# A change to a kernel

A Trainium2 kernel in Tile. Each change is traced through the code before it is run; then its result is given, and at the end why.

## The inputs

From the reference program:

~~~python
D_MODEL = 1024
BATCH = 1
SEQ = 1024
DEPTH = 1
DEC_BATCH = 8
DEC_SEQ = 4
PAST_LEN = 1024
PAGE_SIZE = 128
D_CONV = D_MODEL
CONV_WIDTH = 3
HEAD_DIM = 64
HEADS_PER_GROUP = 8
DILATED_GROUPS = ((128, 1), (512, 4), (2048, 16))
N_GROUPS = 3
D_ATT = HEADS_PER_GROUP * HEAD_DIM
D_QKV = N_GROUPS * D_ATT
D_FF = 4 * D_MODEL
N_BUCKETS = 32
MAX_DISTANCE = 2048
BLOCK = 128
N_MOD = 6
RMS_EPS = 1e-6
ATT_SCALE = HEAD_DIM ** -0.5
PROJ_SIZES = (D_CONV, D_CONV, D_CONV, D_QKV, D_QKV, D_QKV, D_MODEL, D_MODEL)
D_PROJ = 3 * D_CONV + 3 * D_QKV + 2 * D_MODEL
kernel_name = "gated_conv_dilated_swa_hybrid_step"
_drawn_inputs = setup_inputs
def setup_inputs(seed: int = 0) -> dict:
    key = jax.random.key(seed)
    ks = jax.random.split(key, 32)
    f32 = jnp.float32
    def nrm(k, shape, scale=1.0):
        return jax.random.normal(k, shape, f32) * scale
    wb = [min(w, PAST_LEN) for (w, _) in DILATED_GROUPS]
    kv = lambda kk, n: nrm(kk, (DEPTH, DEC_BATCH, n, HEADS_PER_GROUP, HEAD_DIM))
    return {
        "x_prompt": nrm(ks[0], (BATCH, SEQ, D_MODEL)),
        "x_sample": nrm(ks[1], (DEC_BATCH, DEC_SEQ, D_MODEL)),
        "c_prompt": nrm(ks[2], (BATCH, D_MODEL)),
        "c_sample": nrm(ks[3], (DEC_BATCH, D_MODEL)),
        "state_conv": nrm(ks[4], (DEPTH, DEC_BATCH, CONV_WIDTH - 1, D_CONV)),
        "cache_k1": kv(ks[5], wb[0]),
        "cache_v1": kv(ks[6], wb[0]),
        "cache_k2": kv(ks[7], wb[1]),
        "cache_v2": kv(ks[8], wb[1]),
        "cache_k3": kv(ks[9], wb[2]),
        "cache_v3": kv(ks[10], wb[2]),
        "rel_bias": nrm(ks[11], (N_BUCKETS, N_GROUPS * HEADS_PER_GROUP), 0.5),
        "norm1_g": 1.0 + nrm(ks[12], (DEPTH, D_MODEL), 0.02),
        "norm2_g": 1.0 + nrm(ks[13], (DEPTH, D_MODEL), 0.02),
        "w_ada": nrm(ks[14], (DEPTH, D_MODEL, N_MOD * D_MODEL), 0.5 * D_MODEL ** -0.5),
        "b_ada": nrm(ks[15], (DEPTH, N_MOD * D_MODEL), 0.02),
        "w_in": nrm(ks[16], (DEPTH, D_MODEL, D_PROJ), D_MODEL ** -0.5),
        "conv_w": nrm(ks[17], (DEPTH, CONV_WIDTH, D_CONV), CONV_WIDTH ** -0.5),
        "q_norm_g": 1.0 + nrm(ks[18], (DEPTH, HEAD_DIM), 0.02),
        "k_norm_g": 1.0 + nrm(ks[19], (DEPTH, HEAD_DIM), 0.02),
        "w_conv_out": nrm(ks[20], (DEPTH, D_CONV, D_MODEL), D_CONV ** -0.5),
        "w_attn_out": nrm(ks[21], (DEPTH, D_ATT, D_MODEL), D_ATT ** -0.5),
        "w_o": nrm(ks[22], (DEPTH, D_MODEL, D_MODEL), D_MODEL ** -0.5),
        "w_mlp_in": nrm(ks[23], (DEPTH, D_MODEL, D_FF), D_MODEL ** -0.5),
        "w_mlp_out": nrm(ks[24], (DEPTH, D_FF, D_MODEL), D_FF ** -0.5),
    }
def setup_inputs(seed=0):
    import zlib
    import numpy as np
    out = dict(_drawn_inputs(seed))
    spreads = {}
    factors = {'rel_bias': 5.202, 'norm2_g': 6.183, 'q_norm_g': 26.903, 'k_norm_g': 7.802}
    for name, (base, spread) in spreads.items():
        noise = np.random.default_rng([zlib.crc32(name.encode()), seed]).standard_normal(out[name].shape)
        drawn = base * np.exp(spread * noise) if base else spread * noise
        out[name] = __import__('jax').numpy.asarray(drawn.astype(out[name].dtype))
    for name, factor in factors.items():
        out[name] = (out[name] * factor).astype(out[name].dtype)
    return out
~~~

## The kernel

This version passes the check below. Parts that the changes do not touch are left out, as marked.

~~~python
from collections import deque
from contextlib import ExitStack
import numpy as np
import concourse.bass as bass
import concourse.tile as tile
from concourse import mybir
F32 = mybir.dt.float32
F32R = mybir.dt.float32r
AF = mybir.ActivationFunctionType
ALU = mybir.AluOpType
AX = mybir.AxisListType
PSUM = bass.MemoryType.PSUM
DRAM = bass.MemoryType.DRAM
P = 128
T = 1056
NP = 1024
CH = 352
NCH = 3
KD = 8
NPC2 = NP - 2 * CH
H = 264
NPH = NP - 3 * H
N0, N1, N2 = P, 512, 256
ORDER = (1, 2, 0)
NB = 8
NT = 4
HD = 64
EPS = 1e-6
NEG = -1.0e30
LOW = -3.0e38
RW = 383
DIL = (1, 4, 16)
NBLK = 8
NG = 4
NPG, NHF = 34, 5
class Trunk:
    def __init__(self, ctx, tc, t):
        self.tc, self.nc, self.t = tc, tc.nc, t
        pool = lambda **kw: ctx.enter_context(tc.tile_pool(**kw))
        self.cp = pool(name="const", bufs=1)
        self.pg = pool(name="pages", bufs=NPG)
# ... lines 42 to 45 left out
        self.dp = pool(name="scratch", bufs=1, space=DRAM)
        self.bg = deque()
        self.paced = [deque(), deque()]
        self.pause = [0, 0]
# ... lines 50 to 59 left out
    def page(self, name, shape=(P, T), dt=F32):
        return self.pg.tile(list(shape), dt, name=name, tag="pg")
    def half(self, name, shape=(P, 512), dt=F32):
        return self.pg.tile(list(shape), dt, name=name, tag="hf", bufs=NHF)
    def chunk(self, name, shape=(P, CH), dt=F32):
        return self.ck.tile(list(shape), dt, name=name, tag="ck")
    def bank(self, tag):
        tag = {"ada": "s"}.get(tag, tag)
        bufs = {"g": 3, "s": 2}.get(tag, 1)
        return self.pp.tile([P, 512], F32, name="ps_" + tag, tag="ps_" + tag, bufs=bufs)
    def evac(self, out, in_):
        n = 1
        for d in in_.shape[1:]:
            n *= d
        a, d = 0.2 + n / 1120.0, 0.12 + n / 960.0
        if self.act_load + a <= self.dve_load + d:
            self.act_load += a
            self.nc.scalar.copy(out, in_)
        else:
            self.dve_load += d
            self.nc.vector.tensor_copy(out, in_)
    def turn(self, out, in_, ident):
        self.nc.tensor.transpose(out, in_, ident)
    def slot(self):
        due = [f for n, f in self.later if n <= 1]
        self.later = [(n - 1, f) for n, f in self.later if n > 1]
        for f in due:
            f()
        self.credit = min(self.credit + self.rate, 2 * self.rate) if self.bg else 0.0
        before = self.credit
        while self.bg and self.credit > 0:
            try:
                cost = next(self.bg[0])
                if cost is None:
                    break
                self.credit -= cost
            except StopIteration:
                self.bg.popleft()
        self.work = max(0.0, self.work - (before - self.credit))
        for i, lane in enumerate(self.paced):
            self.pause[i] = self.pause[i] - 1 if lane else 0
            while lane and self.pause[i] <= 0:
                try:
                    self.pause[i] += next(lane[0])
                except StopIteration:
                    lane.popleft()
    def flush_later(self):
        while self.later:
            due = [f for n, f in self.later if n <= 1]
            self.later = [(n - 1, f) for n, f in self.later if n > 1]
            for f in due:
                f()
    def need(self, key):
        while key not in self.ready:
            try:
                next(self.bg[0])
            except StopIteration:
                self.bg.popleft()
    def flush_paced(self):
        for lane in self.paced:
            while lane:
                for _ in lane.popleft():
                    pass
    def flush_bg(self):
        while self.bg:
            for _ in self.bg.popleft():
                pass
    def split(self, hi, lo, src, n, hi_on="act", lo_on="dve"):
        nc = self.nc
        if hi_on == "act":
            nc.scalar.copy(hi, src)
        else:
            nc.vector.tensor_copy(hi, src)
        eng = nc.vector if lo_on == "dve" else nc.gpsimd
        eng.tensor_tensor(out=lo, in0=src, in1=hi.bitcast(F32), op=ALU.subtract)
    def wtile(self, name, dt=F32):
        return self.wp.tile([P, 1024], dt, name=name, tag="w", bufs=8)
    def plan_weights(self, srcs):
        self.srcs = srcs
        self.raw, self.wt = {}, {}
        self.nload = self.nprep = 0
        self.prods = deque()
        self.stream = self.products()
        self.nprod = 0
    def load_to(self, i):
        while self.nload <= min(i, len(self.srcs) - 1):
            ws = []
            for src in self.srcs[self.nload]:
                w = self.wtile("wraw")
                self.nc.sync.dma_start(out=w, in_=src)
                ws.append(w)
            self.raw[self.nload] = ws
            self.nload += 1
    def prep_to(self, i, lazy=False):
        while self.nprep <= min(i, len(self.srcs) - 1):
            if len(self.srcs[self.nprep]) == 2:
                return
            self.load_to(self.nprep)
            (w,) = self.raw.pop(self.nprep)
            hi, lo = self.wtile("whi", F32R), self.wtile("wlo", F32R)
            for s in (slice(0, 512), slice(512, 1024)):
                self.nc.scalar.copy(hi[:, s], w[:, s])
            def low(hi=hi, lo=lo, w=w):
                for s in (slice(0, 512), slice(512, 1024)):
                    self.nc.vector.tensor_tensor(out=lo[:, s], in0=w[:, s], in1=hi[:, s].bitcast(F32), op=ALU.subtract)
            if lazy:
                self.later.append((1, low))
            else:
                low()
            del w
            self.wt[self.nprep] = (hi, lo)
            self.nprep += 1
            n = self.nprep
            if n < len(self.srcs) and len(self.srcs[n]) == 1:
                n += 1
            if n < len(self.srcs) and len(self.srcs[n]) == 1:
                self.load_to(n)
    def products(self):
        nc = self.nc
        for i, e in enumerate(self.srcs):
            if len(e) != 2:
                continue
            self.load_to(i)
            r1, r2 = self.raw.pop(i)
            self.nprep = i + 1
            a11, a12, a21, a22 = r1[:, 0:512], r1[:, 512:1024], r2[:, 0:512], r2[:, 512:1024]
            def prod(src):
                w = self.wtile("wprod", F32R)
                self.split(w[:, 0:512], w[:, 512:1024], src, 512)
                self.prods.append(w)
# ... lines 190 to 192 left out
            s1 = self.wtile("ws1")[:, 0:512]
            nc.gpsimd.tensor_tensor(out=s1, in0=a21, in1=a22, op=ALU.add)
            nc.gpsimd.tensor_tensor(out=a21, in0=a11, in1=a21, op=ALU.subtract)
            nc.gpsimd.tensor_tensor(out=a11, in0=s1, in1=a11, op=ALU.subtract)
            nc.gpsimd.tensor_tensor(out=a12, in0=a12, in1=a11, op=ALU.subtract)
            yield
            for a in (s1, a11, a21, a22, a12):
                prod(a)
                yield
    def products_to(self, n):
        while self.nprod < n:
            self.nprod += 1
            next(self.stream, None)
    def pair_job(self, i, fin, after=None):
        nc = self.nc
# ... lines 208 to 210 left out
        for n in range(7):
# ... lines 212 to 215 left out
            if n == 5:
                self.prep_to(i + 1)
            self.products_to(min(n0 + n + 3, self.last_prod))
            w = self.prods.popleft()
            if n == 2:
                self.need("T")
            for p in range(2):
# ... lines 223 to 237 left out
                elif n == 3:
                    nc.vector.tensor_tensor(out=s[p], in0=s[p], in1=ps, op=ALU.add)
                    nc.gpsimd.tensor_tensor(out=z[p], in0=z[p], in1=s[p], op=ALU.add)
                elif n == 4:
                    fin(1, 1, p, z[p], ps, ALU.add, False)
                    nc.vector.tensor_tensor(out=s[p], in0=s[p], in1=ps, op=ALU.add)
                elif n == 5:
                    fin(1, 0, p, s[p], ps, ALU.subtract, True)
                else:
                    fin(0, 1, p, z[p], ps, ALU.add, True)
                self.slot()
            del w
            if after is not None:
                after(n)
    def plain_tiles(self, base, key, consume):
        pre = min(3, NG)
        order = [(i, ch) for ch in range(NCH) for i in range(pre)] + [(i, ch) for i in range(pre, NG) for ch in range(NCH)]
        for i, ch in order:
# ... lines 256 to 258 left out
            self.gemm(ps[:, :CH], self.wt[base + i], range(KD), [(self.xh[k][:, s], self.xl[k][:, s]) for k in range(KD)])
            consume(i, ch, ps)
            if i == NG - 1:
                self.products_to(7 * self.npair + 1 + ch)
            if i < pre:
                if ch == 0:
                    self.prep_to(base + min(i + 1, pre - 1))
                elif ch == 2 and i:
                    self.prep_to(base + min(i + 2, NG - 1))
            elif ch == 0:
                self.prep_to(base + min(i + 1, NG - 1))
            if i == NG - 2 and ch == 2:
                self.load_to(base + NG)
            if ch == 2:
                self.wt.pop(base + i)
            self.slot()
    def operand(self, n, k, p):
        if 2 <= n <= 5:
            i, t = ((0, 0), (1, 1), (0, 1), (1, 0))[n - 2]
            h, l = self.tt[k][i]
            c0 = p * 2 * H + t * H
            if len(h) == 2:
                return h[p][:, t * H:(t + 1) * H], l[p][:, t * H:(t + 1) * H]
            return h[0][:, c0:c0 + H], l[0][:, c0:c0 + H]
        c0 = p * 2 * H + (H if n == 6 else 0)
        k += 4 if n else 0
        return self.xh[k][:, c0:c0 + H], self.xl[k][:, c0:c0 + H]
    def sums(self):
        nc = self.nc
        self.tt = {}
        for k in range(4):
            x = self.xp[k], self.xp[k + 4]
            (b11, b12), (b21, b22) = ([v.rearrange("p (a t n) -> p a t n", a=2, t=2)[:, :, i] for i in range(2)] for v in x)
            nc.vector.tensor_tensor(out=b11, in0=b12, in1=b11, op=ALU.subtract)
            nc.gpsimd.tensor_tensor(out=b12, in0=b22, in1=b12, op=ALU.subtract)
            yield 300
            nc.vector.tensor_tensor(out=b22, in0=b22, in1=b11, op=ALU.subtract)
            yield 300
            nc.gpsimd.tensor_tensor(out=b21, in0=b22, in1=b21, op=ALU.subtract)
            yield 300
            tt = []
            for i, v in enumerate(x):
                w = 2 * H if k == 3 and i == 0 else T
                h, l = [], []
                for c in range(0, T, w):
                    for d, n in ((h, "th"), (l, "tl")):
                        d.append(self.page(n, dt=F32R) if w == T else self.half(n, (P, w), F32R))
                    nc.scalar.copy(h[-1], v[:, c:c + w])
                yield 300
                for j, c in enumerate(range(0, T, w)):
                    nc.vector.tensor_tensor(out=l[j], in0=v[:, c:c + w], in1=h[j].bitcast(F32), op=ALU.subtract)
                tt.append((h, l))
                yield 300
            self.tt[k] = tt
            self.xp[k] = self.xp[k + 4] = None
        self.ready.add("T")
    def gemm(self, ps, w, blocks, ops, mid=None):
        hi, lo = w
        seq = []
        for b, (xh, xl) in zip(blocks, ops):
            s = slice(b * P, (b + 1) * P)
            seq += [(hi[:, s], xh), (hi[:, s], xl), (lo[:, s], xh)]
        n = len(seq)
        for i, (a, x) in enumerate(seq):
            if i == n // 2 and n > 12:
                self.slot()
                if mid is not None:
                    mid()
            self.nc.tensor.matmul(ps, a, x, start=(i == 0), stop=(i == n - 1))
    def sumsq_mm(self, ss, ones, sqh, sql, start, stop):
        self.nc.tensor.matmul(ss, ones, sqh, start=start, stop=False)
        self.nc.tensor.matmul(ss, ones, sql, start=False, stop=stop)
    def neg_rstd(self, out, ss, tmp, r0, eps_ap, eps):
        self.rstd_a(ss, tmp, r0, eps_ap)
        self.rstd_b(out, ss, tmp, r0, eps)
    def rstd_a(self, ss, tmp, r0, eps_ap):
        nc = self.nc
        nc.scalar.activation(tmp, ss, AF.Ln, bias=eps_ap)
        nc.scalar.activation(r0, tmp, AF.Exp, scale=-0.5)
        nc.scalar.activation(tmp, r0, AF.Square, scale=float(0.5 ** 0.5))
    def rstd_b(self, out, ss, tmp, r0, eps):
        nc = self.nc
        nc.vector.scalar_tensor_tensor(out=tmp, in0=ss, scalar=eps, in1=tmp, op0=ALU.add, op1=ALU.mult)
        nc.vector.scalar_tensor_tensor(out=out, in0=tmp, scalar=1.5, in1=r0, op0=ALU.subtract, op1=ALU.mult)
    def modulate(self, c, src, r, mul_t, add_t, out, y):
        nc = self.nc
        n = NPC2 if c == 2 else CH
        for step in range(KD + 3):
            k = step - 3
            if 0 <= k:
                hi, lo = out(k)
                eng = nc.gpsimd if k % 2 else nc.vector
                eng.tensor_tensor(out=lo, in0=y(k), in1=hi.bitcast(F32), op=ALU.subtract)
            k = step - 2
            if 0 <= k < KD:
                nc.scalar.copy(out(k)[0], y(k))
            k = step - 1
            if 0 <= k < KD:
                w = y(k)
# ... lines 358 to 361 left out
                if c == 2:
                    v = w[:, n:CH].rearrange("p (b t) -> p b t", t=NT)
                    for tt, op in ((mul_t, ALU.mult), (add_t, ALU.add)):
                        nc.vector.tensor_tensor(
                            out=v, in0=v, in1=tt[:, k, 1:9].unsqueeze(2).to_broadcast([P, NB, NT]), op=op)
            k = step
            if k < KD and r is not None:
                nc.vector.tensor_tensor(out=y(k), in0=src(k), in1=r, op=ALU.mult)
            yield
    def start(self):
        nc, t = self.nc, self.t
        c = self.cp
        self.cT = c.tile([P, KD, 32], F32, name="cT")
        nc.sync.dma_start(out=self.cT, in_=t["cT"])
        self.xp = xp = [self.page("x") for _ in range(KD)]
        def load_x(ch):
            s = slice(ch * CH, (ch + 1) * CH)
            for k in range(KD):
                nc.sync.dma_start(out=xp[k][:, s], in_=t["xT"][:, k, s])
        nc.scalar.preload_act_table_set("sigmoid_and_others")
        load_x(0)
        self.ident = c.tile([P, P], F32, name="ident")
# ... lines 384 to 386 left out
        self.vec = vec = c.tile([P, 128], F32, name="vec")
# ... lines 388 to 397 left out
        eps = c.tile([P, 2], F32, name="eps")
# ... lines 399 to 401 left out
        self.ones_r = c.tile([P, P], F32R, name="ones_r")
# ... lines 403 to 411 left out
        self.blk_r = c.tile([P, P], F32R, name="blk_r")
        nc.vector.tensor_copy(self.blk_r, blk)
        self.qkg = c.tile([P, 2], F32, name="qkg")
        nc.vector.tensor_scalar(self.qkg[:, 0:1], vec[:, 88:89], -1.0, None, op0=ALU.mult)
        nc.vector.tensor_scalar(self.qkg[:, 1:2], vec[:, 89:90], -8.0, None, op0=ALU.mult)
        self.modT = c.tile([P, 48, 9], F32, name="modT")
        self.mul1 = c.tile([P, KD, 9], F32, name="mul1")
        def stats(ch):
            s = slice(ch * CH, (ch + 1) * CH)
            ss = self.bank("ada")[:, :CH]
            for k in range(KD):
                sq = self.chunk("sq")
                nc.scalar.activation(sq, xp[k][:, s], AF.Square)
                nc.tensor.matmul(ss, one, sq, start=(k == 0), stop=(k == KD - 1))
                if k % 2:
                    yield 300
            tmp, r0, r = self.chunk("ln"), self.chunk("r0"), self.chunk("r")
            self.neg_rstd(r, ss, tmp, r0, eps[:, 0:1], 1024 * EPS)
            yield 300
            for k in range(KD):
                nc.vector.tensor_tensor(out=xp[k][:, s], in0=xp[k][:, s], in1=r, op=ALU.mult)
                if k % 2:
                    yield 300
        def apply(ch):
            s = slice(ch * CH, (ch + 1) * CH)
            for k, _ in enumerate(self.modulate(ch, None, None, self.mul1, self.add1,
                                                lambda k: (self.xh[k][:, s], self.xl[k][:, s]),
                                                lambda k: xp[k][:, s])):
                if k % 2:
                    yield 300
        def rest():
            yield from apply(1)
            self.ready.add(("xn", 1))
            yield from stats(2)
            yield from apply(2)
            self.ready.add(("xn", 2))
            nc.scalar.preload_act_table_set("sigmoid_and_others")
        def run(g, n=1 << 30):
            for _ in range(n):
                if next(g, self) is self:
                    return
        run(stats(0))
        ada = self.ada(0, wada)
        run(ada, 1)
        st1 = stats(1)
        run(st1, 5)
        run(ada)
        self.mod_mul(self.mul1, 8, self.g1)
        self.add1 = self.modT[:, 0:8, :]
        del wada, ada
        self.xh = [self.page("xh", dt=F32R) for _ in range(KD)]
        self.xl = [self.page("xl", dt=F32R) for _ in range(KD)]
        self.prep_to(0)
        run(apply(0))
        self.ready.add(("xn", 0))
        run(st1, 1)
        self.bg.append(st1)
        self.bg.append(rest())
        self.bg.append(self.bias_rows())
        self.bg.append(self.sums())
    def mod_mul(self, out, t0, g):
        nc = self.nc
        nc.vector.tensor_scalar(out, self.modT[:, t0:t0 + 8, :], -32.0, -32.0, op0=ALU.mult, op1=ALU.add)
        nc.vector.tensor_tensor(out=out, in0=out, in1=g.unsqueeze(2).to_broadcast([P, KD, 9]), op=ALU.mult)
    def ada_loads(self, r, ks):
        ws = {}
        for k in ks:
            for h in range(2):
                w = self.page("wada", (P, 1024))
                self.nc.sync.dma_start(
                    out=w, in_=self.t["w_ada"][k * P:(k + 1) * P, r * 2048 + h * 1024:r * 2048 + (h + 1) * 1024])
                ws[k, h] = w
        return ws
    def ada(self, r, ws=None):
        nc = self.nc
        acc = self.bank("o" if r else "ada")
        for k in range(KD):
            if r:
                ws = None
                ws = self.ada_loads(r, [k])
                yield 5
            for c in range(4):
                nc.tensor.matmul(
                    acc[32 * c:32 * c + 32, :], self.cT[:, k, :], ws[k, c // 2][:, (c % 2) * 512:(c % 2 + 1) * 512],
                    start=(k == 0), stop=(k == KD - 1), tile_position=(0, 32 * c))
            if k % 4 == 3 and not r:
                yield 1
        ws = None
        m = self.page("ada_m", (P, 512))
        nc.vector.tensor_copy(m, acc)
        tr = self.bank("pt")
        yield 1
        for b in range(4):
            self.turn(tr[:, b * P:(b + 1) * P], m[:, b * P:(b + 1) * P], self.ident)
        v = tr.rearrange("p (b c x) -> p c b x", b=4, x=32)
        for c in range(4):
            j = r * 16 + c * 4
            nc.vector.tensor_tensor(
                out=self.modT[:, j:j + 4, :], in0=v[:, c, :, 0:9],
                in1=self.b_ada[:, j:j + 4].unsqueeze(2).to_broadcast([P, 4, 9]), op=ALU.add)
        yield 1
    def bias_loads(self):
        nc, t = self.nc, self.t
        rel = self.sm.tile([96, 24], F32, name="rel", tag="rel", bufs=1)
        nc.sync.dma_start(out=rel, in_=t["rel4"][0:96])
        mk = self.page("mk", (8, 384))
        nc.sync.dma_start(out=mk, in_=t["row_mask"])
        oh = self.page("oh", (96, 384))
        nc.sync.dma_start(out=oh, in_=t["row_onehot"])
        self.bias_in = rel, mk, oh
    def bias_rows(self):
        nc = self.nc
        rel, mk, oh = self.bias_in
        self.z = [self.dp.tile([8, P * RW], F32, name=f"z{g}") for g in range(3)]
        rows = self.dp.tile([3, 8, 384], F32, name="rows")
        for g in range(3):
            ps = self.bank("o")
            nc.tensor.matmul(ps[0:8, 0:384], rel[32 * g:32 * g + 32, 8 * g:8 * g + 8], oh[32 * g:32 * g + 32, :],
                             start=True, stop=True)
            rw = self.page("rw", (8, 384))
            nc.vector.tensor_tensor(out=rw, in0=ps[0:8, 0:384], in1=mk, op=ALU.add)
            nc.sync.dma_start(out=rows[g], in_=rw)
            del rw, ps
            yield 1000
        self.bias_in = None
        del rel, mk, oh
        for g in range(3):
            src = rows[g]
            nc.sync.dma_start(
                out=self.z[g].rearrange("h (i y) -> h i y", y=RW),
                in_=src[:, 0:RW].unsqueeze(1).to_broadcast([8, P, RW]))
            yield 1000
    def load_bias(self, g, j):
        nc = self.nc
        z = self.z[g]
        W = 256 if g < 2 else 128
        b = self.half("bias", (P, 2, 256))
        if g < 2:
            for hh in range(2):
                o = (2 * j + hh) * P * RW + 127
                nc.sync.dma_start(out=b[:, hh, :], in_=bass.AP(tensor=z.tensor, offset=z.offset + o, ap=[[RW - 1, P], [1, 256]]))
        else:
            nc.gpsimd.memset(b[:, :, 0:W], NEG)
            for hh in range(2):
                for q in range(2):
                    o = (2 * j + hh) * P * RW + 255
                    nc.sync.dma_start(out=b[64 * q:64 * q + 64, hh, 64 * q:64 * q + 64],
                                      in_=bass.AP(tensor=z.tensor, offset=z.offset + o, ap=[[RW - 1, 64], [1, 64]]))
        return b
    def perm(self, page, g, c):
        n0 = c * CH
        n = NPC2 if c == 2 else CH
        if g == 0:
            return page[:, n0:n0 + n], None
        d = DIL[g]
        L = NP // d
        a0 = n0 // d
        return page[:, 0:NP].rearrange("p (r a) -> p r a", r=d)[:, :, a0:a0 + n // d], d
    def put(self, page, g, c, fn):
        n = NPC2 if c == 2 else CH
        dst, d = self.perm(page, g, c)
        if d is None:
            fn(dst, slice(0, n), None)
        else:
            fn(dst, slice(0, n), d)
        if c == 2:
            fn(page[:, NP:T], slice(n, CH), None)
# ... lines 579 to 581 left out
        def load(i):
            raw = raws[i] = self.page("ybr", (P, 3, CH))
            for x in range(3 if i < 2 else 2):
                nc.sync.dma_start(out=raw[:, x], in_=self.yb_d[3 * i + x][:, ch * CH:(ch + 1) * CH])
        def work(i):
            raw = raws.pop(i)
            h, l = self.page("ybh", (P, 3, CH), F32R), self.page("ybl", (P, 3, CH), F32R)
            for x in range(3 if i < 2 else 2):
                self.split(h[:, x], l[:, x], raw[:, x], CH, lo_on="pool" if x % 2 else "dve")
                out.append((h[:, x], l[:, x]))
            if i < 2:
                load(i + 1)
                self.later.append((2, lambda: work(i + 1)))
# ... lines 595 to 597 left out
    def qk_epilogue(self, is_k, g, j, c, ps, st):
# ... lines 599 to 606 left out
        self.split(sqh, sql, sq, CH, hi_on="dve")
        def stats():
            ss = self.bank("ss")[:, :CH]
            self.sumsq_mm(ss, self.blk_r, sqh, sql, True, True)
            r0 = self.chunk("r0")
            self.rstd_a(ss, sq, r0, self.eps[:, 1:2])
            self.later.append((1, lambda: scale(ss, r0)))
        def scale(ss, r0):
            self.rstd_b(r0, ss, sq, r0, 64 * EPS)
            nc.vector.scalar_tensor_tensor(
                out=qc, in0=qc, scalar=self.qkg[:, is_k:is_k + 1], in1=r0, op0=ALU.mult, op1=ALU.mult)
            if c == 2:
                self.later.append((1, finish))
        def finish():
# ... lines 621 to 629 left out
            if is_k:
                w = (P, 512, NP)[g]
                self.later.append((3, lambda: nc.sync.dma_start(out=self.t["k_out"][g][j], in_=qn[:, NP - w:T])))
        self.later.append((3, stats))
    def store_v(self, g, j, page):
        def f():
            o = self.t["v_out"][g]
            if g == 1:
                self.nc.sync.dma_start(
                    out=o[j, :, 0:512].rearrange("p (r a) -> p r a", r=4),
                    in_=page[:, 0:NP].rearrange("p (r a) -> p r a", r=4)[:, :, P:2 * P])
                self.nc.sync.dma_start(out=o[j, :, 512:544], in_=page[:, NP:T])
            elif g == 0:
                self.nc.sync.dma_start(out=o[j], in_=page[:, NP - P:T])
            else:
                self.nc.sync.dma_start(out=o[j], in_=page)
        self.later.append((3, f))
    def v_epilogue(self, g, j, c, ps, st):
        if c == 0:
            st["v"] = self.page("v")
        def cp(dst, s, d):
            a = ps[:, s]
            if d is not None:
                a = a.rearrange("p (a r) -> p r a", r=d)
            self.evac(dst, a)
        self.put(st["v"], g, c, cp)
        if c == 2:
            self.store_v(g, j, st["v"])
    def conv_h(self, m):
        u = self.u = [self.page("u", (P, NP + 2)) for _ in range(2)]
        us = self.us = [self.sm.tile([P, NB, 6], F32, name="us", tag="us", bufs=2) for _ in range(2)]
# ... lines 661 to 663 left out
        def fin(mi, t, p, a, ps, op, last):
            for dst, sl, four in self.parts(mi, t, p):
                x, y = a[:, sl], ps[:, sl]
                if four:
                    x, y = (v.rearrange("p (b t) -> p b t", t=NT) for v in (x, y))
                self.nc.vector.tensor_tensor(out=dst, in0=x, in1=y, op=op)
        return fin
    def parts(self, mi, t, p):
        c0 = 2 + (2 * p + t) * H
        n = NPH if t and p else H
        yield self.u[mi][:, c0:c0 + n], slice(0, n), False
        if n < H:
            yield self.us[mi][:, :, 2:6], slice(n, H), True
    def conv_c(self, m):
        nc = self.nc
        self.y = [None, None]
        def fin(mi, t, p, a, ps, op, last):
            if not last:
                b = self.chunk("ps_t")[:, :H]
            else:
                b = a
            nc.vector.tensor_tensor(out=b, in0=a, in1=ps, op=op)
            for dst, sl, four in self.parts(mi, t, p):
                x = b[:, sl]
                if four:
                    x = x.rearrange("p (b t) -> p b t", t=NT)
                nc.gpsimd.tensor_tensor(out=dst, in0=dst, in1=x, op=ALU.mult)
        for i in range(2):
            for a in range(3):
# ... lines 693 to 713 left out
    def conv_b(self, m):
        nc = self.nc
        def fin(mi, t, p, a, ps, op, last):
# ... lines 717 to 722 left out
            def mul():
                y = self.y[mi][:, c0:c0 + H]
                nc.gpsimd.tensor_tensor(out=y, in0=y, in1=b, op=ALU.mult)
            if last or mi:
                mul()
            else:
                self.later.append((3, mul))
        def store(i):
            nc.sync.dma_start(out=self.yb_d[m + i], in_=self.y[i])
            self.y[i] = None
# ... lines 733 to 735 left out
    def keep_gate(self, i, g):
        self.nc.scalar.activation(g, g, AF.Sigmoid)
        self.later.append((2, lambda: self.nc.sync.dma_start(out=self.gate_d[i], in_=g)))
    def gate(self, i, c, ps, st):
        if c == 0:
            st["g"] = self.page("graw")
        g = st["g"]
        self.evac(g[:, c * CH:(c + 1) * CH], ps[:, :CH])
        if c == 2:
            del st["g"]
            self.later.append((3, lambda: self.keep_gate(i, g)))
    def gates(self, i):
        gs = [self.page("graw") for _ in range(2)]
        def fin(mi, t, p, a, ps, op, last):
            c0 = (2 * p + t) * H
            self.nc.vector.tensor_tensor(out=gs[mi][:, c0:c0 + H], in0=a, in1=ps, op=op)
        for j, g in enumerate(gs):
            self.later.append((15 + j, lambda j=j, g=g: self.keep_gate(i + j, g)))
        return fin
    def attn_tiles(self, g):
        if g < 2:
            d = DIL[g]
            L = NP // d
# ... lines 759 to 768 left out
    def add_unit(self, g, j, q, k, v):
        u = dict(g=g, j=j, q=q, k=k, v=v, bias=self.bias, vt=None, O=None, st=None)
        tiles = self.attn_tiles(g)
        for i, tl in enumerate(tiles):
            self.items.append((u, tl, i == 0, i == len(tiles) - 1, i))
            self.work += 650 + 570 * tl[2]
        self.work += 600
    def values(self, u):
        nc, v = self.nc, u["v"]
        u["vt"] = vt = self.page("vt", (P, 8, P))
        for h in range(2):
            b = self.bank("pt")
            for i in range(4):
                self.turn(b[:, i * P:(i + 1) * P], v[:, (4 * h + i) * P:(4 * h + i + 1) * P], self.ident)
            self.evac(vt[:, 4 * h:4 * h + 4, :], b.rearrange("p (i f) -> p i f", i=4))
            del b
            yield None
    def sample_values(self, u):
        g, j = u["g"], u["j"]
        b = self.bank("pt")
        self.turn(b[0:32, 0:P], u["v"][:, NP:T], self.ident)
        self.evac(self.vnew[32 * g:32 * g + 32, j * P:(j + 1) * P], b[0:32, 0:P])
    def attention(self):
        st = {}
        s1 = s2 = last = None
        while True:
            it = self.items.popleft() if self.items else None
            if last is not None:
# ... lines 797 to 804 left out
            if it is None and s1 is None and s2 is None:
                if self.done:
                    break
                yield None
                continue
            if it is not None:
                if it[2]:
                    if it[0]["bias"] is None:
                        it[0]["bias"] = self.load_bias(it[0]["g"], it[0]["j"])
                    yield from self.values(it[0])
                self.att_scores(it, st)
                yield 650.0
# ... lines 817 to 834 left out
    def att_scores(self, it, st):
# ... lines 836 to 839 left out
        N = nk * P
        ps = [self.bank("s") for _ in range(2)]
        S = self.half("S")
        if u["st"] is None:
            u["st"] = self.sm.tile([P, 2, 2, 8], F32, name="st", tag="st", bufs=3)
        mx, sm = (u["st"][:, x, :, it[4]] for x in range(2))
        ng = self.sm.tile([P, 2], F32, name="ng", tag="ng", bufs=3)
# ... lines 847 to 859 left out
    def att_tr(self, it, st):
        nk = it[1][2]
        S = st[id(it)]
        ps = self.bank("pt")
        for hh in range(2):
            for kt in range(nk):
                c = hh * nk + kt
                self.turn(
                    ps[:, c * P:(c + 1) * P], S[:, hh * 256 + kt * P:hh * 256 + (kt + 1) * P], self.ident)
        self.evac(S[:, 0:2 * nk * P], ps[:, 0:2 * nk * P])
    def att_pv(self, it, st):
# ... lines 871 to 874 left out
        S = st.pop(id(it))
# ... lines 876 to 913 left out
    def decode(self, g):
        nc, t = self.nc, self.t
        qs, ks = self.samp
        N = (P, 512, 256)[g]
# ... lines 918 to 923 left out
        rel4 = self.sm.tile([P, 24], F32, name="rel4", tag="rel4", bufs=1)
# ... lines 925 to 933 left out
        ps = self.bank("pt")
        nc.tensor.matmul(ps[:, 0:N], lm, oh[:, 0:N], start=True, stop=True)
        nc.vector.tensor_tensor(out=bd, in0=ps[:, 0:N], in1=bd, op=ALU.add)
        yield 1
        ps = self.bank("pt")
        nc.tensor.matmul(ps[:, 0:32], lm, oh[:, N:N + 32], start=True, stop=True)
        for Q in range(2):
            nc.vector.tensor_tensor(out=new[:, Q], in0=ps[:, 0:32], in1=new[:, Q], op=ALU.add)
        del ps
        yield 1
        def kv(shape, srcs):
            ws = []
            for src in srcs:
                w = self.page("kv", shape)
                nc.sync.dma_start(out=w, in_=src)
                ws.append(w)
            return ws
# ... lines 951 to 963 left out
        def vload(Q, x):
            bs = [slice(4 * Q + 2 * i, 4 * Q + 2 * i + 2) for i in range(2)]
            src = {0: lambda b: t["v1"][b], 1: lambda b: t["v2"][b, :, x], 2: lambda b: t["v3"][b, x * P:(x + 1) * P]}[g]
            return kv((P, 2, 512), [src(b).rearrange("b p f -> p b f") for b in bs])
# ... lines 968 to 970 left out
        for Q in range(2):
            ws = kload(Q, 0)
            qp = self.page("dq")
            qb = qp[:, 0:512].rearrange("p (j c m) -> p j c m", j=4, c=4)
            nc.gpsimd.memset(qp[:, 0:512], 0.0)
            for j in range(4):
                for hh in range(2):
# ... lines 978 to 982 left out
            mx = self.sm.tile([P, 8], F32, name="mx", tag="mx", bufs=2)
# ... lines 984 to 1028 left out
            for x in range(nv):
# ... lines 1030 to 1034 left out
                for c in range(4):
                    if x == 0:
                        nc.tensor.matmul(ps[32 * c:32 * c + 32, :], pn[:, 32 * c:32 * c + 32], self.vnew,
                                         start=True, stop=False, tile_position=(0, 32 * c))
                for c in range(4):
                    nc.tensor.matmul(ps[32 * c:32 * c + 32, :], pt[:, x * P + 32 * c:x * P + 32 * c + 32],
                                     vs[c // 2][:, c % 2], start=(x > 0), stop=True, tile_position=(0, 32 * c))
                if x:
                    nc.vector.tensor_tensor(out=acc, in0=ps, in1=acc, op=ALU.add)
# ... lines 1044 to 1051 left out
    def sample_merge(self):
        nc = self.nc
        wk = self.sm.tile([P, 12], F32, name="wk2", tag="wk2", bufs=1)
        for Q in range(2):
            d = self.dst[:, 3 * Q:3 * Q + 3]
            M = wk[:, 0:1]
            nc.vector.tensor_reduce(M, d[:, :, 64], AX.X, ALU.max)
            nc.vector.tensor_scalar(wk[:, 1:4], d[:, :, 64], M, None, op0=ALU.subtract)
            nc.scalar.activation(wk[:, 1:4], wk[:, 1:4], AF.Exp)
            nc.vector.tensor_tensor(out=wk[:, 4:7], in0=wk[:, 1:4], in1=d[:, :, 65], op=ALU.mult)
# ... lines 1062 to 1081 left out
    def merge(self, j):
# ... lines 1083 to 1090 left out
        nc.vector.tensor_tensor(out=M[:, 0], in0=M[:, 0], in1=mm[2], op=ALU.max)
        nc.vector.tensor_tensor(out=wk[:, :, 0], in0=wk[:, :, 0], in1=M[:, 0:1].to_broadcast([P, 3, 16]), op=ALU.subtract)
        nc.scalar.activation(wk[:, :, 0], wk[:, :, 0], AF.Exp)
        nc.vector.tensor_tensor(out=wk[:, :, 1], in0=wk[:, :, 0], in1=wk[:, :, 1], op=ALU.mult)
# ... lines 1095 to 1103 left out
        for g in range(3):
# ... lines 1105 to 1113 left out
            else:
                nc.gpsimd.tensor_tensor(out=acc, in0=acc, in1=o, op=ALU.add)
            del o
            yield 1
# ... lines 1118 to 1123 left out
    def run(self):
        nc, t, c = self.nc, self.t, self.cp
        self.samp = [c.tile([P, 12, 32], F32, name=f"samp{i}") for i in range(2)]
        self.vnew = c.tile([96, 512], F32, name="vnew")
        self.uo = c.tile([P, KD, 18], F32, name="uo")
        self.os = c.tile([P, 4, 32], F32, name="os")
        self.dst = c.tile([P, 6, 66], F32, name="dst")
        self.oh, self.ol = {}, {}
        self.npair = 0
        self.x1_d = self.dp.tile([KD, P, T], F32, name="x1_d")
        self.hid_d = self.dp.tile([4 * NBLK, P, T], F32, name="hid_d")
        self.o_d = [self.dp.tile([4, P, NP], F32, name=f"o_d{g}") for g in range(3)]
        self.st_d = [self.dp.tile([4, 2, 2, NP], F32, name=f"st_d{g}") for g in range(3)]
        self.w_d = self.dp.tile([4, 3, 2, NP], F32, name="w_d")
        self.yb_d = self.dp.tile([KD, P, T], F32, name="yb_d")
        self.gate_d = self.dp.tile([16, P, T], F32, name="gate_d")
        w_in = t["w_in"]
        jobs, srcs = [], []
        def add(job, *slabs):
            jobs.append(job)
            srcs.append(slabs)
# ... lines 1145 to 1179 left out
        self.flush_bg()
        self.flush_later()
        nc.scalar.preload_act_table_set("natural_log_exp_and_others")
        self.tt = None
        self.bg.append(self.attention())
        st = {}
        yc = {}
        for ji in range(ji, nb):
            kd, g, j = jobs[ji]
            for ch in range(NCH):
# ... lines 1190 to 1199 left out
                if ch == 0:
                    self.prep_to(ji + 1)
                    if kd == "k":
                        self.bias = self.load_bias(g, j)
                if kd == "v" and ch == 2:
                    self.add_unit(g, j, st["q"], st["k"], st["v"]["v"])
                    st = {}
                    if (g, j) == units[-1]:
                        self.done = True
                        self.rate = 1500.0
                    else:
# ... lines 1211 to 1220 left out
        def sig(i, ch):
            p = self.chunk("sg")
            nc.sync.dma_start(out=p, in_=self.gate_d[i][:, ch * CH:(ch + 1) * CH])
            sgs.append(p)
# ... lines 1225 to 1228 left out
        for n, (ch, m) in enumerate(seq):
# ... lines 1230 to 1233 left out
            ps = self.bank("g")
            self.gemm(ps[:, :CH], self.wt.pop(base + n), range(KD), yc[ch], mid=lambda: self.prep_to(base + n + 2))
            if n % 3 == 0:
                mcp = self.page("mc", (P, 3, CH))
# ... lines 1238 to 1253 left out
        for n, (m, ch) in enumerate(seq):
# ... lines 1255 to 1272 left out
            if x == 0 and ch == 0:
                self.prep_to(base + i + 1)
            if x == 1 and ch == 2:
                self.wt.pop(base + i)
# ... lines 1277 to 1281 left out
        def load_x1():
            if len(x1) < KD:
                x = self.page("x1")
                nc.sync.dma_start(out=x, in_=t["xT"][:, len(x1), :])
                x1.append(x)
# ... lines 1287 to 1292 left out
        nc.scalar.preload_act_table_set("natural_log_exp_and_others")
        self.xp = x1
        self.ready.discard("T")
        self.rate = 600.0
        sss = [self.bank(b)[:, :CH] for b in ("ss", "pt", "o")]
        def project(i, m, ch):
# ... lines 1299 to 1301 left out
            self.gemm(ps[:, :CH], self.wt[i], range(KD), [(mixh[k, ch], mixl[k, ch]) for k in range(KD)],
                      mid=lambda: self.prep_to(i + 2, True))
            self.residual(x1[m], ps, gate1, m, ch)
            self.later.append((2, lambda: nc.sync.dma_start(out=self.x1_d[m][:, s], in_=x1[m][:, s])))
            sq = self.chunk("sq")
            def f():
                nc.scalar.activation(sq, x1[m][:, s], AF.Square)
                self.later.append((1, g))
            def g():
                sqh, sql = self.chunk("sqh", dt=F32R), self.chunk("sql", dt=F32R)
                self.split(sqh, sql, sq, CH, hi_on="dve", lo_on="pool")
                self.later.append((4, lambda: self.sumsq_mm(sss[ch], self.ones_r, sqh, sql, m == 0, m == KD - 1)))
            self.later.append((1, f))
            self.slot()
        for chs in ((0, 1), (2,)):
# ... lines 1317 to 1321 left out
            def tail(ch):
# ... lines 1323 to 1336 left out
                if ch == 2:
                    yield from self.sums()
            self.later.append((7, lambda chs=chs, tail=tail: self.bg.extend(tail(ch) for ch in chs)))
            for m in range(KD):
# ... lines 1341 to 1344 left out
        def hidden(i, ch, ps):
            if ch == 0:
                hp[i] = self.page("hid")
            y = self.chunk("rl")
            nc.scalar.activation(y, ps[:, :CH], AF.Relu)
            nc.scalar.activation(hp[i][:, ch * CH:(ch + 1) * CH], y, AF.Square)
            if ch == 2:
                self.later.append((2, lambda: keep(i)))
        def keep(i):
            nc.sync.dma_start(out=self.hid_d[i], in_=hp.pop(i))
        def hidden2(i):
            for j in range(2):
                hp[i + j] = self.page("hid")
                self.later.append((15 + j, lambda j=j: keep(i + j)))
            def fin(mi, t, p, a, ps, op, last):
                c0 = (2 * p + t) * H
                b = a if last else self.chunk("ps_t")[:, :H]
                nc.vector.tensor_tensor(out=b, in0=a, in1=ps, op=op)
                nc.scalar.activation(b, b, AF.Relu)
                nc.scalar.activation(hp[i + mi][:, c0:c0 + H], b, AF.Square)
            return fin
        raw, hid = {}, {}
        def fetch(m):
            if m < 4 * NBLK:
                raw[m] = self.page("hraw")
                nc.sync.dma_start(out=raw[m], in_=self.hid_d[m])
        def cut(m):
            if m < 4 * NBLK:
                h, l = hid[m] = self.page("hh", dt=F32R), self.page("hl", dt=F32R)
                self.split(h, l, raw.pop(m), T)
        y1 = []
        def load_y1(n):
            for _ in range(n):
                y = self.page("y1")
                nc.sync.dma_start(out=y, in_=self.x1_d[len(y1)])
                y1.append(y)
# ... lines 1381 to 1395 left out
        def copy(n):
            for _ in range(n):
                next(copies, None)
# ... lines 1399 to 1428 left out
    def residual(self, x, ps, gate, m, c):
# ... lines 1430 to 1434 left out
        if c == 2:
            tmp = self.sm.tile([P, NB, NT], F32, name="rs", tag="rs", bufs=2)
# ... lines 1437 to 1441 left out
    def cache_copies(self):
        t = self.t
        for a, b in (("k1T", "sk1"), ("v1", "sv1"), ("k2T", "sk2"), ("v2", "sv2"), ("k3T", "sk3"), ("v3", "sv3")):
            for i in range(NB):
                self.nc.sync.dma_start(out=t[b][i], in_=t[a][i])
                yield
def _bucket(dist):
    d = np.asarray(dist, np.int64)
    ratio = np.maximum(d, 1).astype(np.float32) / np.float32(16)
    large = 16 + (np.log(ratio).astype(np.float32) / np.float32(np.log(2048 / 16)) * np.float32(16)).astype(np.int32)
    return np.where(d < 16, d, np.minimum(large, 31))
# ... lines 1453 to 1508 left out
_IN = [
# ... lines 1510 to 1517 left out
_OUT = [
# ... lines 1519 to 1524 left out
def _slabs(w, mt):
    k, m = w.shape[0] // P, w.shape[1] // P
    a = w.reshape(k, P, m, P).transpose(2, 1, 0, 3)
    if mt > 1:
        a = a.reshape(m // mt, mt, P, k, P).transpose(0, 2, 1, 3, 4)
    return a.reshape(m // mt, P, mt * k * P)
def _layout(i):
# ... lines 1532 to 1545 left out
    vec[:, 88] = np.tile(i["q_norm_g"].reshape(HD), 2)
    vec[:, 89] = np.tile(i["k_norm_g"].reshape(HD), 2)
# ... lines 1548 to 1550 left out
    d["rel4"] = np.tile(i["rel_bias"], (4, 1))
# ... lines 1552 to 1559 left out
    def kT(a):
        return a.reshape(NB, -1, 4, P).transpose(0, 3, 2, 1)
# ... lines 1562 to 1599 left out
def build(tc, t):
    t = dict(t)
    for n in "kv":
        t[n + "_out"] = [t.pop(f"{n}_out{g}") for g in range(3)]
    with ExitStack() as ctx:
        k = Trunk(ctx, tc, t)
        with tc.manual_schedule():
            k.run()
def kernel(**inputs):
# ... lines 1609 to 1613 left out
    for name, shape in _IN:
        t[name] = nc.dram_tensor("in_" + name, shape, F32, kind="ExternalInput").ap()
    for name, shape in _OUT:
        t[name] = nc.dram_tensor("out_" + name, shape, F32, kind="ExternalOutput").ap()
# ... lines 1618 to 1622 left out
~~~

## The check

Each version is built for the chip and then run in the instruction-level simulator with its race detector on. The run must end, and the outputs must be finite and agree with the reference within bounds. A version can fail by a data race, a semaphore race, a deadlock, NaN or inf, wrong values, a read of memory that it has not written, or a refusal by the build. The simulator fills memory that was never written with NaN and refuses most reads of bytes that still belong to an earlier tile. Tile gives a tile its slot at its first write; tiles of one tag take their slots in the order in which the code first writes them, while other ready work may be reordered; a deadlock over slots is found when the kernel is built.

## Change 1, to the kernel above

~~~diff
--- before.py
+++ after.py
@@ -286,16 +286,24 @@
     def sums(self):
         nc = self.nc
         self.tt = {}
-        for k in range(4):
+        def quarters(k):
+            return [v.rearrange("p (a t n) -> p a t n", a=2, t=2)[:, :, i] for v in (self.xp[k], self.xp[k + 4]) for i in range(2)]
+        for step in range(6):
+            if step < 4:
+                b11, b12, b21, b22 = quarters(step)
+                nc.vector.tensor_tensor(out=b11, in0=b12, in1=b11, op=ALU.subtract)
+                nc.gpsimd.tensor_tensor(out=b12, in0=b22, in1=b12, op=ALU.subtract)
+                yield 300
+            if 1 <= step < 5:
+                b11, b12, b21, b22 = quarters(step - 1)
+                nc.vector.tensor_tensor(out=b22, in0=b22, in1=b11, op=ALU.subtract)
+                yield 150
+                nc.gpsimd.tensor_tensor(out=b21, in0=b22, in1=b21, op=ALU.subtract)
+                yield 150
+            k = step - 2
+            if k < 0:
+                continue
             x = self.xp[k], self.xp[k + 4]
-            (b11, b12), (b21, b22) = ([v.rearrange("p (a t n) -> p a t n", a=2, t=2)[:, :, i] for i in range(2)] for v in x)
-            nc.vector.tensor_tensor(out=b11, in0=b12, in1=b11, op=ALU.subtract)
-            nc.gpsimd.tensor_tensor(out=b12, in0=b22, in1=b12, op=ALU.subtract)
-            yield 300
-            nc.vector.tensor_tensor(out=b22, in0=b22, in1=b11, op=ALU.subtract)
-            yield 300
-            nc.gpsimd.tensor_tensor(out=b21, in0=b22, in1=b21, op=ALU.subtract)
-            yield 300
             tt = []
             for i, v in enumerate(x):
                 w = 2 * H if k == 3 and i == 0 else T
@@ -440,9 +448,12 @@
                 if k % 2:
                     yield 300
         def rest():
-            yield from apply(1)
+            st2 = stats(2)
+            for c in apply(1):
+                yield c
+                yield next(st2)
             self.ready.add(("xn", 1))
-            yield from stats(2)
+            yield from st2
             yield from apply(2)
             self.ready.add(("xn", 2))
             nc.scalar.preload_act_table_set("sigmoid_and_others")
@@ -454,21 +465,22 @@
         ada = self.ada(0, wada)
         run(ada, 1)
         st1 = stats(1)
-        run(st1, 5)
+        run(st1)
         run(ada)
         self.mod_mul(self.mul1, 8, self.g1)
         self.add1 = self.modT[:, 0:8, :]
         del wada, ada
         self.xh = [self.page("xh", dt=F32R) for _ in range(KD)]
         self.xl = [self.page("xl", dt=F32R) for _ in range(KD)]
-        self.prep_to(0)
-        run(apply(0))
+        self.prep_to(0, True)
+        ap0 = apply(0)
+        run(ap0, 1)
+        self.flush_later()
+        run(ap0)
         self.ready.add(("xn", 0))
-        run(st1, 1)
-        self.bg.append(st1)
         self.bg.append(rest())
+        self.bg.append(self.sums())
         self.bg.append(self.bias_rows())
-        self.bg.append(self.sums())
     def mod_mul(self, out, t0, g):
         nc = self.nc
         nc.vector.tensor_scalar(out, self.modT[:, t0:t0 + 8, :], -32.0, -32.0, op0=ALU.mult, op1=ALU.add)
~~~

### Trace

1. The hunks in order.
   - `sums` becomes a six-step pipeline over k. It touches the `x` pages in place and writes the `th`/`tl` tiles of tags `pg` and `hf`.
   - `rest` interleaves `stats(2)` with `apply(1)`: chunks of tag `ck`, one bank of tag `ps_s`, and `xp[k]` columns 352..703 and 704..1055.
   - `run(st1, 5)` becomes `run(st1)`, ahead of the second half of `ada`.
   - `prep_to(0, True)` defers the low half of the first weight, and `flush_later` runs after the first piece of `apply(0)`.
   - The leftover `st1` entry in `bg` goes away, and `sums` moves in front of `bias_rows`.

2. Sums arithmetic. Is each quarter still read in its right state? For one k the order is b11 = b12 - b11, b12 = b22 - b12, one step later b22 = b22 - b11, then b21 = b22 - b21. Step 0 does the first pair for k=0. Step 1 does it for k=1, then the second pair for k=0. Step 2 does k=2, then k=1, then splits k=0. Step 4 has no first pair, does the second pair for k=3 and splits k=2. Step 5 splits k=3. Different k use different pages (`xp[k]`, `xp[k + 4]`), and a page is set to None only after its split. At step 5 the largest index is still k=3. The values are unchanged.

3. Generator counts in `rest`. `stats` yields at k=1,3,5,7 (four), once after `neg_rstd`, and four times in the multiply loop: nine. `modulate` yields 11 times, and `apply` passes on k=1,3,5,7,9: five. So `next(st2)` is called five times and cannot raise StopIteration; four yields remain for `yield from st2`. `apply(2)` starts after them. The columns of chunk 1 and chunk 2 are disjoint, and `ss` is read by `neg_rstd` inside the fifth `next`. No wrong order here.

4. `run(st1)`. Does finishing it early lack data? The multiplies touch the same `xp[k][:, s]` that the Square pass already read, and `r` is written before them. `ada` holds one `ps_s` bank and `st1` the other; the tag has two. `apply(1)` used to follow all of `st1` and still does. Closed.

5. Lazy weight prep. `self.later.append((1, low))` holds `w`, `hi`, `lo`; `flush_later` runs it inside `start`, before any printed gemm. The raw tile is kept alive by the closure's default. The low half is therefore written before `self.wt[0]` is used.

6. Page count during `sums`. Tag `pg` has `NPG` = 34 slots. After `start`: `x` 8, `xh` 8, `xl` 8 = 24. Each k < 3 adds two `th` and two `tl` pages, then drops two `x` pages. For k=3, i=0 has w = 528 and takes four `hf` tiles; i=1 takes two pages.
   - k=0 peak: 16 + 8 + 4 = 28, then 26.
   - k=1 peak: 16 + 6 + 4 + 4 = 30, then 28.
   - k=2 peak: 16 + 4 + 8 + 4 = 32, then 30.
   - k=3 peak: 16 + 2 + 12 + 2 = 32, then 30.
   So `sums` leaves two slots of 34 at its peak.

7. What else holds pages then? `bias_loads` writes `mk = self.page("mk", (8, 384))` and `oh = self.page("oh", (96, 384))`; both have tag `pg`, whatever their shape. They stay in `self.bias_in` until `bias_rows` sets it to None and deletes its locals. The call of `bias_loads` is in a left-out line. `self.bias_in = None` and `del rel, mk, oh` in the passing order came before `sums`. In the new order they come after it. If the loads sit early in `start`, as a prefetch with 16 `wada` pages would allow, the peak of `sums` becomes 32 + 2 = 34 with nothing else.

8. Can the peak be met with no other page live? After `start` the background runs under `slot` in `plain_tiles`. There `gate` takes `st["g"] = self.page("graw")`. With `pre` = 3, tiles i=0,1,2 interleave over ch, so three `graw` pages live through nine tiles; then i=3 has one through tiles 9 to 11. Each is kept until `keep_gate`, due three slots later, and its DMA, two slots after that. So at least one `graw` is live from the first plain tile until five slots after the last gate is consumed.

9. The other end is `if n == 2: self.need("T")` in the first pair job, which forces `sums` to finish. Between the last `consume` and that point are one plain slot and four pair slots (n=0,1 times p=0,1; a four-block gemm has n=12 and calls no slot of its own). Slot 3 fires `keep_gate`, slot 5 fires its DMA: the last `graw` is released just there. By then a first pair job of either kind has its two pages coming in: `gates` makes two `graw`, `conv_h` two `u`. The old order fits even when forced there: 32 + 2 = 34. With `mk` and `oh` still held the sum is 36 once both are written, and 35 with one.

10. Does it come earlier instead? `rest` is complete once the left-out need of xn 2 is met, by tile 6 at the latest if the keys are used as named. `sums` costs 2400 + 4800 = 7200 in yields and is next in line, where formerly 6000 of `bias_rows` stood. The rate is not printed. Any rate puts k=2 or k=3 either in the plain tiles (34 + at least one `graw`) or in the first pair job (34 + the pair's pages). The narrow gap just as the last gate leaves is the only escape, and two of the peaks would have to fall in it.

11. If `sums` did get through, the next stretch is no easier. It ends with 16 + 14 = 30 pages. `bias_rows` then has `mk`, `oh` and an `rw`: 33, leaving one slot. A pair of `gates` or `conv_h` needs two, and `conv_c` adds two `y` pages. That is 35 or more while `bias_rows` is pending, since `need("T")` no longer drives it.

12. What does the shortage become? The copy `nc.scalar.copy(h[-1], v[:, c:c + w])` needs a `pg` slot. The holders are `mk`/`oh`, released only by later `bias_rows` instructions, and `graw`, whose `AF.Sigmoid` is also on the ScalarE queue behind that copy. The kernel runs under `tc.manual_schedule()`, which keeps each engine's instructions in the order written, so the Sigmoid cannot pass it. `bias_rows` comes after `sums` in `bg`, and same-tag first writes keep code order. That is a cycle over slots, found at build.

13. Weighing. The arithmetic, the generator counts and the weight prep close. The swap of `sums` and `bias_rows` keeps two pages alive across a stretch with no spare slots, and it is met on nearly any pacing. The remaining doubt is the unseen place of `bias_loads` and the unseen rate. The forecast is a slot deadlock found when the kernel is built.

Verdict before the run: it deadlocks (chance of passing: 17 in 100).

### Result

The version deadlocked.

~~~text
DeadlockException: Deadlock detected!
Tile ps_o_835 (needed by I-836, InstMatmult from kernel.py::541) is waiting for a slot of tag 'ps_o' (without tag= or offset=, a tile's tag is its name) of pool 'psum' (bufs=1); all of that tag's slots are held by ps_o_811.
Tile tl_747 (needed by I-762, InstTensorTensor from kernel.py::317) is waiting for a slot of tag 'pg' of pool 'pages' (bufs=34); all of that tag's slots are held by graw_469, graw_526, mk_173, oh_175, th_648, th_665, th_686, th_703, th_742, th_746, tl_649, tl_666, tl_687, tl_704, tl_743, x_102, x_103, x_99, xh_323, xh_324, xh_325, xh_326, xh_327, xh_328, xh_329, xh_330, xl_331, xl_332, xl_333, xl_334, xl_335, xl_336, xl_337, xl_338.
If the tiles on a line above must be live at the same time, raise bufs= for their tag or give some of them another tag.
  line 1630, in kernel: with tile.TileContext(nc) as tc:
~~~

## Trying a fix

Steps 7 and 12 found it: `mk_173` and `oh_175`, with two `graw`, six `th`, five `tl`, three `x` and sixteen `xh`/`xl`, fill all 34 slots before `tl_747`. `ps_o_835` waits in `bias_rows` behind `ps_o_811`. Queueing `sums` before `bias_rows` set it off.

~~~diff
--- before.py
+++ after.py
@@ -480,6 +480,6 @@
         self.ready.add(("xn", 0))
         self.bg.append(rest())
+        self.bg.append(self.bias_rows())
         self.bg.append(self.sums())
-        self.bg.append(self.bias_rows())
     def mod_mul(self, out, t0, g):
         nc = self.nc
~~~

With `bias_rows` first, `mk` and `oh` give up their slots before the peak of `sums`, and the same point counts 33 pages of 34 with `tl_747` in. The six-step `sums`, the interleaved `rest`, the early `st1` and the lazy weight half stay. The pages per k equal those of the passing version. The remaining risks are the unprinted rate, the chunk count and a fault that the first deadlock hid; they weigh little. Chance of passing: 86 in 100.

The patched version passed the check.

The run confirms that returning `mk` and `oh` before `sums` cures the fault on the check; the patched version was not run on a chip. It gives up the change's early place for `sums` and orders more than needed: only the part of `bias_rows` up to `del rel, mk, oh` has to come first, not the broadcast DMAs after it. The other hunks passed together, and none was tested alone.

## Why change 1 failed

The deciding rule joins the check's description with step 12: tiles of one tag are first written in code order, and under `tc.manual_schedule()` each engine keeps its instructions in the order written, so a write that lacks a slot cannot wait for a release that depends on tiles of that tag written later or on work behind that write on its engine. In the original kernel `bias_rows` stood first, and its adds and matmuls had read `mk` and `oh` before `sums` wrote its first `th`.

On a chip. The build stops while the instructions are being ordered, so no program exists and nothing reaches a chip.

The trace in hindsight. The cause was right. Steps 7 and 12 decided it: `mk` and `oh` are held across `sums` and released only by later work.

Step 6 is false in "k=2 peak: 16 + 4 + 8 + 4 = 32". The first page of the pair, by the numbering `x_98`, is missing from the holders, so it was already released. The demand of `sums` at `tl_747` is 16 + 3 + 12 = 31, which leaves three slots, not two. The other peaks of step 6, that of k=3 included, count the first page of their pair in the same way.

Steps 7, 9 and 10 inherit it: 31 + 2 is 33, not 34, and the 36 and 35 of step 9 become 35 and 34. The "no spare slots" of step 13 is false for the same reason: with `mk` and `oh` held, one slot is spare. One `graw` makes 34, which fits, so step 10 is false in that one `graw` is enough to overflow; two make 35.

Step 12 is false in "The copy `nc.scalar.copy(h[-1], v[:, c:c + w])` needs a `pg` slot": the blocked write is the Vector subtract into `tl_747`. Its ScalarE chain is therefore not the reported one, and it missed the `ps_o` wait.

The place of `bias_loads` and the rate rested on left-out lines; the message settles that both pages were live and two `graw` with them. Step 11's later shortage was not run; the patched version frees both pages before `sums`.

To carry over. When background generators that share a page tag are reordered, list the tiles each holds from before its first step and add them to the peak of whichever now runs first. Then check that their release does not lie behind the write that needs the slot.
